# A change to a kernel

A Trainium2 kernel in Tile for eight cores. Each change is traced through the code before it is run; then its result is given, and at the end why.

## The inputs

From the reference program:

~~~python
D_MODEL = 1024
BATCH = 1
SEQ = 512
DEPTH = 1
N_META = 16
BLOCK = 128
PAD = BLOCK - N_META
CHUNK = 64
HG_HEADS = D_MODEL // 128
HG_DK = 128
HG_DV = 128
HG_KDIM = HG_HEADS * HG_DK
HG_WIDTH = HG_HEADS * HG_DV
DA_HEADS = D_MODEL // 128
DA_D = 64
DA_WIDTH = DA_HEADS * 2 * DA_D
ROPE_DIM = DA_D // 4
ROPE_THETA = 500000.0
EPS = 1e-6
PROJ_SIZES = (HG_KDIM, HG_KDIM, HG_WIDTH, HG_WIDTH,
              DA_WIDTH, DA_WIDTH, DA_WIDTH, DA_WIDTH, D_MODEL, D_MODEL)
PROJ_WIDTH = sum(PROJ_SIZES)
kernel_name = "hgrn2_diffattn_gated_hybrid"
_drawn_inputs = setup_float32
def setup_float32(seed: int = 0) -> dict:
    key = jax.random.key(0)
    ks = jax.random.split(key, 14)
    f32 = jnp.float32
    nrm = lambda k, shape, s: jax.random.normal(k, shape, f32) * s
    return {
        "x": nrm(ks[0], (BATCH, SEQ, D_MODEL), 1.0),
        "meta_tokens": nrm(ks[1], (N_META, D_MODEL), 1.0),
        "norm_g": 1.0 + nrm(ks[2], (DEPTH, D_MODEL), 0.02),
        "w_in": nrm(ks[3], (DEPTH, D_MODEL, PROJ_WIDTH), D_MODEL ** -0.5),
        "hg_lb_logits": nrm(ks[4], (DEPTH + 1, HG_KDIM), 0.5),
        "hg_norm_g": 1.0 + nrm(ks[5], (DEPTH, HG_DV), 0.02),
        "da_lambda": nrm(ks[6], (DEPTH, 4, DA_D), 0.1),
        "da_norm_g": 1.0 + nrm(ks[7], (DEPTH, 2 * DA_D), 0.02),
        "w_branch_a": nrm(ks[8], (DEPTH, HG_WIDTH, D_MODEL), HG_WIDTH ** -0.5),
        "w_branch_b": nrm(ks[9], (DEPTH, DA_WIDTH, D_MODEL), DA_WIDTH ** -0.5),
        "w_out": nrm(ks[10], (DEPTH, D_MODEL, D_MODEL), D_MODEL ** -0.5),
        "final_g": 1.0 + nrm(ks[11], (D_MODEL,), 0.02),
    }
def setup_float32(seed=0):
    import zlib
    import numpy as np
    out = dict(_drawn_inputs(seed))
    spreads = {}
    factors = {'norm_g': 3.44, 'hg_norm_g': 8.0, 'da_norm_g': 8.0, 'final_g': 2.827}
    for name, (base, spread) in spreads.items():
        noise = np.random.default_rng([zlib.crc32(name.encode()), seed]).standard_normal(out[name].shape)
        drawn = base * np.exp(spread * noise) if base else spread * noise
        out[name] = __import__('jax').numpy.asarray(drawn.astype(out[name].dtype))
    for name, factor in factors.items():
        out[name] = (out[name] * factor).astype(out[name].dtype)
    return out
def setup_inputs():
    return {k: jnp.asarray(v).astype(jnp.bfloat16) for k, v in setup_float32(0).items()}
~~~

## The kernel

This version passes the check below.

~~~python
import math
import numpy as np
import ml_dtypes
import concourse.bass as bass
from concourse import mybir
F32 = mybir.dt.float32
BF = mybir.dt.bfloat16
ALU = mybir.AluOpType
ACT = mybir.ActivationFunctionType
AX = mybir.AxisListType
D = 1024
EPS = 1e-6
LAM_INIT = 0.8 - 0.6 * math.exp(-0.3 * 0)
GROUPS = [list(range(8))]
LV = 6
def input_shard_spec():
    return {}
def _constants():
    r = np.arange(128)
    neg = np.where(r[None, :] <= r[:, None], 0.0, -1e30).astype(np.float32)
    swap = np.zeros((128, 128), np.float32)
    half = 8
    inv = 500000.0 ** (-np.arange(half, dtype=np.float32) * 2.0 / 16)
    pos = np.arange(528, dtype=np.float32)
    ang = pos[:, None] * inv[None, :].astype(np.float32)
    cos, sin = np.cos(ang), np.sin(ang)
    c = np.ones((128, 528), np.float32)
    s = np.zeros((128, 528), np.float32)
    for b in (0, 64):
        for j in range(half):
            a, e = b + j, b + half + j
            c[a] = cos[:, j]
            c[e] = cos[:, j]
            s[a] = sin[:, j]
            s[e] = -sin[:, j]
            swap[e, a] = 1.0
            swap[a, e] = 1.0
    lm = np.zeros((128, LV, 32), np.float32)
    sp = (r % 32)[:, None]
    tt = np.arange(32)[None, :]
    lm[:, 0] = sp == tt
    for i, h in enumerate((1, 2, 4, 8, 16)):
        lm[:, i + 1] = (sp // (2 * h) == tt // (2 * h)) & ((sp // h) % 2 == 0) & ((tt // h) % 2 == 1)
    c1 = np.concatenate([neg, swap, lm.reshape(128, -1)], 1)
    c2 = np.concatenate([c, s], 1)
    return c1.astype(ml_dtypes.bfloat16), c2.astype(ml_dtypes.bfloat16)
def kernel(tc, ins, outs):
    nc = tc.nc
    x, meta, w_in = ins["x"], ins["meta_tokens"], ins["w_in"]
    out = outs[0]
    c1n, c2n = _constants()
    c1d = nc.inline_tensor(c1n, name="cst_a")
    c2d = nc.inline_tensor(c2n, name="cst_b")
    with (
        tc.sbuf_pool(name="sb", bufs=1) as sb,
        tc.sbuf_pool(name="rot", bufs=2) as rot,
        tc.psum_pool(name="pj", bufs=2) as pjp,
        tc.psum_pool(name="sp", bufs=2) as spp,
        tc.psum_pool(name="op", bufs=2) as opp,
        tc.psum_pool(name="wk", bufs=2) as wkp,
    ):
        def pj(shape=(128, 512), dt=F32):
            return pjp.tile(list(shape), dt, name="pj", tag="pj")
        def wk(shape=(128, 512), dt=F32):
            return wkp.tile(list(shape), dt, name="wk", tag="wk")
        def sp(shape=(128, 512), dt=F32):
            return spp.tile(list(shape), dt, name="sp", tag="sp")
        def op(shape=(128, 512), dt=F32):
            return opp.tile(list(shape), dt, name="op", tag="op")
        xs = [sb.tile([128, D], BF, name=f"x{j}") for j in range(4)]
        mt = sb.tile([16, D], BF, name="mt")
        for j in range(4):
            nc.sync.dma_start(out=xs[j][:], in_=x[0, 128 * j:128 * (j + 1), :])
        sm = sb.tile([8, 128], BF, name="sm")
        nc.scalar.dma_start(out=sm[:], in_=ins["norm_g"][0, :].rearrange("(k p) -> k p", p=128))
        nc.scalar.dma_start(out=mt[:], in_=meta[:, :])
        ident = sb.tile([128, 128], BF, name="ident")
        nc.gpsimd.memset(ident[:], 0.0)
        nc.gpsimd.affine_select(out=ident[:], in_=ident[:], compare_op=ALU.not_equal, fill=1.0, base=0,
                                pattern=[[-1, 128]], channel_multiplier=1)
        ident = ident[:]
        mhalf = sb.tile([128, 8], F32, name="mhalf")
        nc.gpsimd.memset(mhalf[:], -0.5)
        pid = nc.sync.partition_id()
        wv = w_in[0].rearrange("(k p) c -> p k c", p=128)
        sec = dict(hq=0, hf=1, hi=2, hz=3, aq=4, ak=5, av=6, az=7, ga=8, gb=9)
        wt = {n: sb.tile([128, 8, 128], BF, name=f"w_{n}") for n in sec if n not in ("hi", "av", "hz", "az")}
        wvv = sb.tile([128, 8, 256], BF, name="w_v")
        wzz = sb.tile([128, 8, 256], BF, name="w_z")
        wt["hi"], wt["av"] = wvv[:, :, 0:128], wvv[:, :, 128:256]
        wt["hz"], wt["az"] = wzz[:, :, 0:128], wzz[:, :, 128:256]
        def load_w(n):
            nc.sync.dma_start(out=wt[n][:, :, :], in_=wv[:, :, bass.ds(pid * 128 + sec[n] * 1024, 128)])
        load_w("hf")
        sm2 = sb.tile([4, 128], BF, name="sm2")
        nc.sync.dma_start(out=sm2[0:2, :], in_=ins["hg_lb_logits"][:, bass.ds(pid * 128, 128)])
        nc.gpsimd.dma_start(out=sm2[2:3, :], in_=ins["hg_norm_g"][:, :])
        nc.gpsimd.dma_start(out=sm2[3:4, :], in_=ins["da_norm_g"][:, :])
        lamr = sb.tile([128, 256], BF, name="lamr")
        nc.gpsimd.dma_start(
            out=lamr[:], in_=ins["da_lambda"][0].rearrange("a b -> (a b)").unsqueeze(0).to_broadcast([128, 256]))
        load_w("hq")
        load_w("ak")
        c1 = sb.tile([128, 256 + LV * 32], BF, name="c1")
        c2 = sb.tile([128, 1056], BF, name="c2")
        nc.sync.dma_start(out=c2[:], in_=c2d[:, :])
        nc.sync.dma_start(out=c1[:], in_=c1d[:, :])
        load_w("aq")
        load_w("hi")
        load_w("av")
        for n in ("hz", "az", "ga", "gb"):
            load_w(n)
        neg, swap = c1[:, 0:128], c1[:, 128:256]
        lmask = c1[:, 256:].rearrange("p (l t) -> p l t", l=LV)
        cosT, sinT = c2[:, 0:528], c2[:, 528:1056]
        wA = sb.tile([128, 8, D], BF, name="wA")
        wB = sb.tile([128, 8, D], BF, name="wB")
        wO = sb.tile([128, 8, D], BF, name="wO")
        for t, n in ((wA, "w_branch_a"), (wB, "w_branch_b"), (wO, "w_out")):
            v = ins[n][0].rearrange("(k p) c -> p k c", p=128)
            for q in range(4):
                nc.sync.dma_start(out=t[:, 2 * q:2 * q + 2, :], in_=v[:, 2 * q:2 * q + 2, :])
        xr = sb.tile([64, D], BF, name="xr")
        nc.sync.dma_start(out=xr[:], in_=x[0, bass.ds(pid * 64, 64), :])
        fgr = sb.tile([128, 512], BF, name="fgr")
        for hf_ in range(2):
            nc.sync.dma_start(out=fgr[64 * hf_:64 * hf_ + 64, :],
                              in_=ins["final_g"][512 * hf_:512 * hf_ + 512].unsqueeze(0).to_broadcast([64, 512]))
        warm = sb.tile([128, 1], F32, name="warm")
        nc.scalar.activation(warm[:], mhalf[:, 0:1], ACT.Exp)
        wz = sb.tile([128, 512], BF, name="wz")
        nc.vector.memset(wz[:], 0.0)
        ones = sb.tile([128, 128], F32, name="ones")
        nc.vector.memset(ones[:], 1.0)
        pwm = pj()
        def keep_warm(n):
            for _ in range(n):
                nc.tensor.matmul(pwm[:], wz[:, 0:128], wz[:], start=True, stop=True)
        keep_warm(5)
        uT = sb.tile([128, 8, 512], BF, name="uT")
        uTm = sb.tile([128, 8, 32], BF, name="uTm")
        nc.gpsimd.memset(uTm[:, :, 0:16], 0.0)
        cols = sb.tile([128, 12], F32, name="cols")
        ss = sb.tile([128, 10], F32, name="ss")
        rs = sb.tile([128, 5], F32, name="rs")
        dgr = sb.tile([128, 5, 128], F32, name="dgr")
        pst = pj((128, 8), BF)
        def tpose(j, nv):
            pt = (wk, sp)[j % 2]([128, nv, 128], BF)
            pt2 = op([128, 8 - nv, 128], BF)
            for k in range(8):
                nc.tensor.transpose(pt[:, k, :] if k < nv else pt2[:, k - nv, :], xs[j][:, 128 * k:128 * k + 128],
                                    ident)
            if j == 0:
                nc.tensor.transpose(pst[:], sm[:], ident[0:8, 0:8])
                nc.vector.tensor_copy(cols[:, 0:8], pst[:])
            c = slice(128 * j, 128 * j + 128)
            nc.vector.tensor_mul(uT[:, 0:nv, c], pt[:, 0:nv, :],
                                 cols[:, 0:nv].unsqueeze(2).to_broadcast([128, nv, 128]))
            for k in range(nv, 8):
                nc.scalar.activation(uT[:, k, c], pt2[:, k - nv, :], ACT.Copy, scale=cols[:, k:k + 1])
        def stats(src, j, on_act):
            n = src.shape[0]
            junk = sb.tile([n, D], BF, name=f"jk{j}")
            s0 = ss[0:n, j:j + 1]
            if on_act:
                nc.scalar.activation(junk[:], src[:], ACT.Square, scale=1.0 / 32, accum_out=s0)
                nc.gpsimd.tensor_scalar(s0, s0, EPS, None, ALU.add)
            else:
                nc.vector.tensor_tensor_reduce(junk[:], src[:], src[:], 1.0 / D, EPS, ALU.mult, ALU.add, s0)
            nc.gpsimd.tensor_tensor(out=rs[0:n, j:j + 1], in0=s0, in1=mhalf[0:n, 0:1], op=ALU.pow)
        with tc.manual_schedule(engines={mybir.EngineType.Activation, mybir.EngineType.DVE, mybir.EngineType.PE}):
            stats(xs[0], 0, True)
            tpose(0, 6)
            keep_warm(1)
            stats(mt, 4, True)
            tpose(1, 6)
            keep_warm(1)
            pt = pj([128, 8, 16], BF)
            for k in range(8):
                nc.tensor.transpose(pt[:, k, :], mt[:, 128 * k:128 * k + 128], ident[0:16, 0:16])
            stats(xs[1], 1, True)
            tpose(2, 6)
            keep_warm(1)
            tpose(3, 6)
            keep_warm(3)
            stats(xs[2], 2, True)
            nc.vector.tensor_mul(uTm[:, :, 16:32], pt[:], cols[:, 0:8].unsqueeze(2).to_broadcast([128, 8, 16]))
            stats(xs[3], 3, False)
            nc.vector.tensor_scalar(dgr[0:16, 4, 0:16], ident[0:16, 0:16], rs[0:16, 4:5], None, ALU.mult)
            for j in range(4):
                nc.vector.tensor_scalar(dgr[:, j, :], ident, rs[:, j:j + 1], None, ALU.mult)
        rsh = sb.tile([128, 4], F32, name="rsh")
        nc.gpsimd.tensor_scalar(rsh[:], rs[:, 0:4], 0.5, None, ALU.mult)
        rep = sb.tile([16, 4, 32], F32, name="rep")
        nc.gpsimd.memset(rep[:], 0.0)
        nc.gpsimd.tensor_copy(rep[:, :, 16:32], ident[0:16, 0:16].unsqueeze(1).to_broadcast([16, 4, 16]))
        rmeta = sb.tile([128, 1], F32, name="rmeta")
        def proj(n, with_meta=False):
            ps = pj()
            pm = op([128, 16]) if with_meta else None
            for k in range(8):
                nc.tensor.matmul(ps[:], wt[n][:, k, :], uT[:, k, :], start=k == 0, stop=k == 7)
                if with_meta:
                    nc.tensor.matmul(pm[:], wt[n][:, k, :], uTm[:, k, 16:32], start=k == 0, stop=k == 7)
            return ps, pm
        rb = sb.tile([128, 528], F32, name="rb")
        prb, prm = sp(), wk([128, 17])
        for j in range(4):
            nc.tensor.matmul(prb[:, 128 * j:128 * j + 128], ones[:], dgr[:, j, :], start=True, stop=True)
        nc.tensor.matmul(prm[:, 0:16], ones[0:16, :], dgr[0:16, 4, 0:16], start=True, stop=True)
        nc.tensor.matmul(prm[:, 16:17], rep[:].rearrange("p a t -> p (a t)"), rs[0:16, 4:5], start=True, stop=True)
        nc.scalar.copy(rb[:, 0:16], prm[:, 0:16])
        nc.scalar.copy(rmeta[:], prm[:, 16:17])
        nc.scalar.copy(rb[:, 16:528], prb[:])
        rbs = rb[:, 16:528]
        pst2 = op([128, 4], BF)
        nc.tensor.transpose(pst2[:], sm2[:], ident[0:4, 0:4])
        nc.vector.tensor_copy(cols[:, 8:12], pst2[:])
        lbt = sb.tile([128, 4], F32, name="lbt")
        nc.vector.tensor_sub(lbt[:, 0:1], cols[:, 8:9], cols[:, 9:10])
        nc.scalar.activation(lbt[:, 0:1], lbt[:, 0:1], ACT.Tanh, scale=0.5)
        fa, fb, fnb = lbt[:, 1:2], lbt[:, 2:3], lbt[:, 3:4]
        nc.vector.tensor_scalar(fa, lbt[:, 0:1], 0.25, 0.75, ALU.mult, ALU.add)
        nc.vector.tensor_scalar(fb, lbt[:, 0:1], -0.25, 0.25, ALU.mult, ALU.add)
        nc.vector.tensor_scalar(fnb, lbt[:, 0:1], 0.25, -0.25, ALU.mult, ALU.add)
        ps, pm = proj("hf", True)
        th = sb.tile([128, 528], F32, name="th")
        nc.vector.tensor_mul(th[:, 0:16], pm[:], rb[:, 0:16])
        nc.vector.tensor_mul(th[:, 16:528], ps[:], rbs)
        nc.scalar.activation(th[:], th[:], ACT.Tanh, scale=0.5)
        F = {1: sb.tile([128, 528], F32, name="F1")}
        K = {1: sb.tile([128, 528], BF, name="K1")}
        nc.vector.tensor_scalar(F[1][:], th[:], fb, fa, ALU.mult, ALU.add)
        nc.scalar.activation(K[1][:], th[:], ACT.Identity, scale=fnb, bias=fb)
        ps, _ = proj("hq")
        qd = sb.tile([128, 512], BF, name="qd")
        nc.vector.tensor_mul(qd[:], ps[:], rbs)
        Q = {1: sb.tile([128, 512], BF, name="Q1")}
        nc.vector.tensor_mul(Q[1][:], qd[:], F[1][:, 16:528])
        cosr = sb.tile([128, 528], F32, name="cosr")
        sinr = sb.tile([128, 528], F32, name="sinr")
        nc.gpsimd.tensor_mul(cosr[:], rb[:], cosT)
        nc.gpsimd.tensor_mul(sinr[:], rb[:], sinT)
        qk = {}
        kTm = sb.tile([128, 32], BF, name="kTm")
        nc.gpsimd.memset(kTm[:], 0.0)
        for n, scl in (("ak", 1.0), ("aq", 0.125)):
            ps, pm = proj(n, n == "ak")
            w = 528 if n == "ak" else 512
            m0 = w - 512
            a = sb.tile([128, w], BF, name=f"ra_{n}")
            b = sb.tile([128, w], BF, name=f"rb_{n}")
            nc.vector.tensor_mul(b[:, m0:], ps[:], sinr[:, 16:528])
            nc.vector.tensor_mul(a[:, m0:], ps[:], cosr[:, 16:528])
            r = sb.tile([128, w], BF, name=f"rot_{n}")
            psw = wk()
            nc.tensor.matmul(psw[:], swap, b[:, m0:], start=True, stop=False)
            nc.tensor.matmul(psw[:], ident, a[:, m0:], start=False, stop=True)
            nc.scalar.mul(r[:, m0:], psw[:], scl)
            if pm is not None:
                nc.vector.tensor_mul(b[:, 0:16], pm[:], sinr[:, 0:16])
                nc.vector.tensor_mul(a[:, 0:16], pm[:], cosr[:, 0:16])
                psw2 = op([128, 16])
                nc.tensor.matmul(psw2[:], swap, b[:, 0:16], start=True, stop=False)
                nc.tensor.matmul(psw2[:], ident, a[:, 0:16], start=False, stop=True)
                nc.scalar.copy(r[:, 0:16], psw2[:])
            if pm is not None:
                for hh in range(2):
                    pr = slice(64 * hh, 64 * hh + 64)
                    nc.scalar.copy(kTm[pr, 16 * hh:16 * hh + 16], psw2[pr, :])
            qk[n] = r
        qT, kT = qk["aq"], qk["ak"]
        V = sb.tile([128, 5, 256], BF, name="V")
        for rb_ in (0, 2):
            pv = pj()
            for b in range(2):
                for k in range(8):
                    nc.tensor.matmul(pv[:, 256 * b:256 * b + 256], uT[:, k, 128 * (rb_ + b):128 * (rb_ + b) + 128],
                                     wvv[:, k, :], start=k == 0, stop=k == 7)
            for b in range(2):
                nc.scalar.mul(V[:, rb_ + b + 1, :], pv[:, 256 * b:256 * b + 256], rs[:, rb_ + b:rb_ + b + 1])
        pv = wk()
        for k in range(8):
            a = k % 4
            nc.tensor.matmul(pv[32 * a:32 * a + 32, 0:256], uTm[:, k, :], wvv[:, k, :], start=k < 4, stop=k >= 4,
                             tile_position=(0, 32 * a))
        nc.scalar.mul(V[:, 0, :], pv[:, 0:256], rmeta[:])
        AT = sb.tile([128, 4, 512], BF, name="AT")
        for c in range(4):
            nc.gpsimd.memset(AT[:, c, 128 * c:128 * c + 128], 0.0)
        Km = sb.tile([128, 4, 32], BF, name="Km")
        nc.gpsimd.memset(Km[:, :, 0:16], 0.0)
        P = [[sb.tile([128, 128 + 128 * (i + 1)], BF, name=f"P{i}{h}") for h in range(2)] for i in range(4)]
        for i in range(4):
            for h in range(2):
                nc.gpsimd.memset(P[i][h][:, 0:128].rearrange("p (a t) -> p a t", a=4)[:, :, 0:16], 0.0)
        h = 1
        while h < 256:
            nb = F[h].shape[1]
            if h >= 16:
                nb = 512 // h
            off = F[h].shape[1] - nb
            Fh = F[h][:, off:].rearrange("p (b two) -> p b two", two=2)
            F[2 * h] = sb.tile([128, nb // 2], F32, name=f"F{2 * h}")
            (nc.vector if h == 1 else nc.gpsimd).tensor_mul(F[2 * h][:], Fh[:, :, 0], Fh[:, :, 1])
            ko = 0 if h < 16 else (16 if K[h].shape[1] == 528 else 0)
            kv = K[h][:, ko:].rearrange("p (b two h) -> p b two h", two=2, h=h)
            nkb = kv.shape[1]
            K[2 * h] = sb.tile([128, nkb * 2 * h], BF, name=f"K{2 * h}")
            kn = K[2 * h][:].rearrange("p (b two h) -> p b two h", two=2, h=h)
            nc.gpsimd.tensor_mul(kn[:, :, 0, :], kv[:, :, 0, :], Fh[:, :, 1].unsqueeze(2).to_broadcast([128, nkb, h]))
            nc.scalar.copy(kn[:, :, 1, :], kv[:, :, 1, :])
            so = (nb - 512 // h) // 2
            qv = Q[h][:].rearrange("p (b two h) -> p b two h", two=2, h=h)
            Q[2 * h] = sb.tile([128, 512], BF, name=f"Q{2 * h}")
            qn = Q[2 * h][:].rearrange("p (b two h) -> p b two h", two=2, h=h)
            nc.vector.tensor_mul(qn[:, :, 1, :], qv[:, :, 1, :],
                                 Fh[:, so:, 0].unsqueeze(2).to_broadcast([128, 256 // h, h]))
            nc.vector.tensor_copy(qn[:, :, 0, :], qv[:, :, 0, :])
            h *= 2
        nc.gpsimd.tensor_copy(Km[:, :, 16:32], K[16][:, 0:16].unsqueeze(1).to_broadcast([128, 4, 16]))
        Kmb = Km[:].rearrange("p a t -> p (a t)")
        Q512 = sb.tile([128, 256], BF, name="Q512")
        nc.vector.tensor_scalar(Q512[:], Q[256][:, 256:512], F[256][:, 0:1], None, ALU.mult)
        gcol = sb.tile([128, 2], F32, name="gcol")
        nc.vector.tensor_scalar(gcol[:, 0:1], cols[:, 10:11], 0.5, None, ALU.mult)
        nc.vector.tensor_scalar(gcol[:, 1:2], cols[:, 11:12], 0.5 * (1.0 - LAM_INIT), None, ALU.mult)
        lamp = sb.tile([128, 2, 64], F32, name="lamp")
        lams = sb.tile([128, 4], F32, name="lams")
        nlam = lams[:, 3:4]
        lr = lamr[:].rearrange("p (a b c) -> p a b c", a=2, b=2)
        nc.vector.tensor_mul(lamp[:], lr[:, :, 0, :], lr[:, :, 1, :])
        nc.vector.tensor_reduce(lams[:, 0:2], lamp[:], axis=AX.X, op=ALU.add)
        nc.scalar.activation(lams[:, 0:2], lams[:, 0:2], ACT.Exp)
        nc.vector.tensor_sub(lams[:, 2:3], lams[:, 1:2], lams[:, 0:1])
        nc.vector.tensor_scalar(lams[:, 3:4], lams[:, 2:3], -LAM_INIT, None, ALU.add)
        sg = sb.tile([128, 8, 2, 64], BF, name="sg")
        sgr = sb.tile([128, 8, 2, 64], BF, name="sgr")
        snd = [sb.tile([128, 8, 64], BF, name=f"snd{n}") for n in "AB"]
        rcv = [sb.tile([128, 8, 64], BF, name=f"rcv{n}") for n in "AB"]
        fo = sb.tile([128, 512], BF, name="fo")
        fin = sb.tile([128, 8, 512], BF, name="fin")
        nm = sb.tile([128, 8, 2], F32, name="nm")
        ls = sb.tile([128, 8, 2], F32, name="ls")
        nc.gpsimd.memset(ls[:], 0.0)
        dg = sb.tile([128, 8, 128], BF, name="dg")
        ob = sb.tile([128, 2, 512], BF, name="ob")
        stt = sb.tile([128, 2, 4], F32, name="stt")
        dd = sb.tile([128, 2, 4, 128], BF, name="dd")
        zz = sb.tile([128, 4, 256], BF, name="zz")
        for rb_ in (0, 2):
            pz = pj()
            tz = rot.tile([128, 2, 256], BF, name="tz", tag="tz")
            for b in range(2):
                t_ = slice(128 * (rb_ + b), 128 * (rb_ + b) + 128)
                for k in range(8):
                    nc.tensor.matmul(pz[:, 256 * b:256 * b + 256], uT[:, k, t_], wzz[:, k, :], start=k == 0,
                                     stop=k == 7)
                nc.scalar.activation(tz[:, b, :], pz[:, 256 * b:256 * b + 256], ACT.Tanh,
                                     scale=rsh[:, rb_ + b:rb_ + b + 1])
            nc.vector.scalar_tensor_tensor(zz[:, rb_:rb_ + 2, :], tz[:], 1.0,
                                           pz[:].rearrange("p (b c) -> p b c", b=2), ALU.add, ALU.mult)
        def finish(o, T, br, i):
            junk = rot.tile([128, 128], BF, name="junk", tag="junk")
            q_ = slice(128 * i, 128 * i + 128)
            st = stt[:, br, i:i + 1]
            nc.scalar.activation(junk[:], o, ACT.Square, scale=128.0 ** -0.5, accum_out=st)
            nc.gpsimd.tensor_scalar(st, st, EPS, None, ALU.add)
            nc.gpsimd.tensor_tensor(out=st, in0=st, in1=mhalf[:, 0:1], op=ALU.pow)
            nc.vector.tensor_mul(ob[:, br, q_], o, zz[:, i, 128 * br:128 * br + 128])
            nc.vector.tensor_scalar(dd[:, br, i, :], ident, st, rs[:, i:i + 1], ALU.mult, ALU.mult)
            nc.tensor.matmul(T, ob[:, br, q_], dd[:, br, i, :], start=True, stop=True)
            nc.scalar.mul(snd[br][:, 2 * i:2 * i + 2, :].rearrange("p s f -> p (s f)"), T, gcol[:, br:br + 1])
        def ks(hh):
            t = K[hh]
            return t[:, t.shape[1] - 512:]
        pa, pb = sp(), sp()
        lev = [(qd[:], ks(1)), (Q[1][:], ks(1)), (Q[2][:], ks(2)), (Q[4][:], ks(4)), (Q[8][:], ks(8)),
               (Q[16][:], ks(16))]
        for l, (qq, kk) in enumerate(lev):
            for c in range(4):
                for a in range(4):
                    j = 4 * c + a
                    dst = pa if l < 4 else pb
                    o = (l % 4) * 128 + c * 32
                    nc.tensor.matmul(dst[32 * a:32 * a + 32, o:o + 32], kk[:, 32 * j:32 * j + 32],
                                     qq[:, 32 * j:32 * j + 32], start=True, stop=True,
                                     tile_position=(0, 32 * a))
        for c in range(4):
            for a in (0, 2):
                j = 4 * c + a
                nc.tensor.matmul(pb[32 * a:32 * a + 32, 256 + c * 32:288 + c * 32], ks(32)[:, 32 * j:32 * j + 32],
                                 Q[32][:, 32 * j + 32:32 * j + 64], start=True, stop=True,
                                 tile_position=(0, 32 * a))
        ma = sb.tile([128, 4, 4, 32], BF, name="ma")
        mb = sb.tile([128, 2, 4, 32], BF, name="mb")
        for dst, src, l0, nl in ((ma, pa, 0, 4), (mb, pb, 4, 2)):
            nc.vector.tensor_mul(dst[:], src[:, 0:128 * nl].rearrange("p (l c t) -> p l c t", l=nl, c=4),
                                 lmask[:, l0:l0 + nl, :].unsqueeze(2).to_broadcast([128, nl, 4, 32]))
        nc.vector.tensor_add(ma[:, 0:2], ma[:, 0:2], ma[:, 2:4])
        nc.vector.tensor_add(ma[:, 0:2], ma[:, 0:2], mb[:])
        ATd = AT[:].rearrange("p s (t e) -> p (s t) e", e=32)
        for a in range(4):
            pr = slice(32 * a, 32 * a + 32)
            dview = ATd[pr, a::20, :]
            nc.vector.tensor_add(dview, ma[pr, 0], ma[pr, 1])
            if a in (0, 2):
                nc.scalar.copy(ATd[pr, a + 1::20, :], pb[pr, 256:384].rearrange("p (c t) -> p c t", c=4))
        p1, p2, p3 = wk(), wk(), sp()
        nc.tensor.matmul(p1[:, 0:128], ks(128)[:, 0:128], Q[128][:, 128:256], start=True, stop=True)
        nc.tensor.matmul(p1[:, 128:384], K[256][:, 0:128], Q[256][:, 256:512], start=True, stop=True)
        nc.tensor.matmul(p1[:, 384:512], ks(128)[:, 256:384], Q[128][:, 384:512], start=True, stop=True)
        nc.tensor.matmul(p2[:, 0:256], K[256][:, 128:256], Q[256][:, 256:512], start=True, stop=True)
        for c in range(4):
            nc.tensor.matmul(p2[0:64, 256 + 64 * c:320 + 64 * c], ks(64)[:, 128 * c:128 * c + 64],
                             Q[64][:, 128 * c + 64:128 * c + 128], start=True, stop=True)
        nc.tensor.matmul(p3[:, 0:256], Kmb, Q[256][:, 0:256], start=True, stop=True)
        nc.tensor.matmul(p3[:, 256:512], Kmb, Q512[:], start=True, stop=True)
        nc.scalar.copy(AT[:, 0, 128:512], p1[:, 0:384])
        nc.scalar.copy(AT[:, 2, 384:512], p1[:, 384:512])
        nc.scalar.copy(AT[:, 1, 256:512], p2[:, 0:256])
        for c in range(4):
            nc.vector.tensor_copy(AT[0:64, c, 128 * c + 64:128 * c + 128], p2[0:64, 256 + 64 * c:320 + 64 * c])
        ATm = sb.tile([128, 512], BF, name="ATm")
        nc.scalar.copy(ATm[:], p3[:])
        oA = op()
        for i in range(4):
            o = oA[:, 128 * i:128 * i + 128]
            nc.tensor.matmul(o, ATm[:, 128 * i:128 * i + 128], V[:, 0, 0:128], start=True, stop=False)
            for s in range(i + 1):
                nc.tensor.matmul(o, AT[:, s, 128 * i:128 * i + 128], V[:, s + 1, 0:128], start=False, stop=s == i)
        TA = wk()
        for i in range(4):
            q_ = slice(128 * i, 128 * i + 128)
            finish(oA[:, q_], TA[:, q_], 0, i)
        def attn_block(i):
            nk = 128 * (i + 1)
            q_ = slice(128 * i, 128 * i + 128)
            off = 0 if i == 3 else 16
            Ss = [sp(), sp()]
            o = op([128, 4, 128])
            mc = [o[:, 3, 16 * h:16 * h + 16] if i == 3 else Ss[h][:, 0:16] for h in range(2)]
            if i == 3:
                nc.tensor.matmul(o[:, 3, 0:32], qT[:, q_], kTm[:], start=True, stop=True)
            else:
                for h in range(2):
                    hp = slice(64 * h, 64 * h + 64)
                    nc.tensor.matmul(mc[h], qT[hp, q_], kT[hp, 0:16], start=True, stop=True)
            for h in range(2):
                hp = slice(64 * h, 64 * h + 64)
                nc.tensor.matmul(Ss[h][:, off:off + nk], qT[hp, q_], kT[hp, 16:16 + nk], start=True, stop=False)
            for h in range(2):
                nc.tensor.matmul(Ss[h][:, off + nk - 128:off + nk], ident, neg, start=False, stop=True)
            for h in range(2):
                S, mcols = Ss[h], mc[h]
                idx = 2 * i + h
                if i < 3:
                    nc.vector.tensor_reduce(nm[:, idx, 0:1], S[:, 0:nk + 16], axis=AX.X, op=ALU.max, negate=True)
                    nc.scalar.activation(P[i][h][:, 112:128 + nk], S[:, 0:nk + 16], ACT.Exp, bias=nm[:, idx, 0:1],
                                         accum_out=ls[:, idx, 0:1])
                else:
                    nc.vector.tensor_reduce(nm[:, idx, 1:2], mcols, axis=AX.X, op=ALU.max, negate=True)
                    nc.vector.tensor_reduce(nm[:, idx, 0:1], S[:], axis=AX.X, op=ALU.max, negate=True)
                    nc.vector.tensor_tensor(nm[:, idx, 0:1], nm[:, idx, 0:1], nm[:, idx, 1:2], op=ALU.min)
                    nc.scalar.activation(P[i][h][:, 112:128], mcols, ACT.Exp, bias=nm[:, idx, 0:1],
                                         accum_out=ls[:, idx, 1:2])
                    nc.scalar.activation(P[i][h][:, 128:640], S[:], ACT.Exp, bias=nm[:, idx, 0:1],
                                         accum_out=ls[:, idx, 0:1])
                    nc.vector.tensor_add(ls[:, idx, 0:1], ls[:, idx, 0:1], ls[:, idx, 1:2])
                pm_ = P[i][h][:, 0:128].rearrange("p (a t) -> p a t", a=4)
                nc.gpsimd.tensor_copy(pm_[:, 0:3, 16:32], pm_[:, 3:4, 16:32].to_broadcast([128, 3, 16]))
                nc.vector.reciprocal(ls[:, idx, 0:1], ls[:, idx, 0:1])
                if h == 0:
                    nc.vector.tensor_scalar(dg[:, idx, :], ident, ls[:, idx, 0:1], None, ALU.mult)
                else:
                    nc.vector.tensor_scalar(dg[:, idx, :], ident, ls[:, idx, 0:1], nlam, ALU.mult, ALU.mult)
            PTs = sb.tile([128, 128 * (i + 2)], BF, name=f"PT{i}")
            pt = wk()
            for b in range(i + 1, -1, -1):
                tgt = pt[:, 128 * b:128 * b + 128] if b < 4 else o[:, 2, :]
                for h in range(2):
                    l_ = P[i][h][:, 128 * b:128 * b + 128]
                    nc.tensor.matmul(tgt, l_, dg[:, 2 * i + h, :], start=h == 0, stop=h == 1)
            nb = min(4, i + 2)
            nc.scalar.copy(PTs[:, 0:128 * nb], pt[:, 0:128 * nb])
            if i == 3:
                nc.vector.tensor_copy(PTs[:, 512:640], o[:, 2, :])
            for b in range(i + 2):
                nc.tensor.matmul(o[:, 0, :], PTs[:, 128 * b:128 * b + 128], V[:, b, 128:256], start=b == 0,
                                 stop=b == i + 1)
            finish(o[:, 0, :], o[:, 1, :], 1, i)
        for i in (3, 2, 1, 0):
            attn_block(i)
        for ab, n in enumerate(("ga", "gb")):
            ps, _ = proj(n)
            zr = rot.tile([128, 512], F32, name="zr", tag="zr")
            nc.vector.tensor_mul(zr[:], ps[:], rbs)
            t = rot.tile([128, 512], BF, name="tg", tag="tz")
            nc.scalar.activation(t[:], zr[:], ACT.Tanh, scale=0.5)
            nc.vector.tensor_scalar(sg[:, :, ab, :], t[:].rearrange("p (s f) -> p s f", s=8), 0.5, 0.5, ALU.mult,
                                    ALU.add)
        pair = sb.tile([128, 128], F32, name="pair")
        for a in range(2):
            for b in range(2):
                nc.gpsimd.tensor_copy(pair[64 * a:64 * a + 64, 64 * b:64 * b + 64],
                                      ident[64 * a:64 * a + 64, 64 * a:64 * a + 64])
        m_ = sb.tile([128, 8, 64], BF, name="m")
        mA = sb.tile([128, 8, 64], BF, name="mA")
        mB = sb.tile([128, 8, 64], BF, name="mB")
        def branch(ab, half, dst):
            w = (wA, wB)[ab]
            y = wk([128, 4, 64])
            for d in range(4):
                for k in range(8):
                    c = 128 * (4 * half + d)
                    nc.tensor.matmul(y[:, d, :], w[:, k, c:c + 128], rcv[ab][:, k, :], start=k == 0, stop=k == 7)
            hs = slice(4 * half, 4 * half + 4)
            nc.vector.tensor_mul(dst[:, hs, :], y[:], sgr[:, hs, ab, :])
        with tc.collective(replica_groups=GROUPS, shared_outs=[rcv[0][:], rcv[1][:], sgr[:], fin[:]], sems=4) as cc:
            def swap_rows(dst, src, i):
                inc = cc.remote_dma_broadcast_einops(dst, src, remote_sem=cc.sems[i], rearrange="R p S f -> S p R f")
                cc.wait_inc(cc.sems[i], inc, acquire=[dst])
            swap_rows(rcv[0][:], snd[0][:], 0)
            swap_rows(sgr[:].rearrange("p r a f -> p r (a f)"), sg[:].rearrange("p r a f -> p r (a f)"), 1)
            swap_rows(rcv[1][:], snd[1][:], 2)
            for half in range(2):
                branch(0, half, mA)
            for half in range(2):
                branch(1, half, mB)
                hs = slice(4 * half, 4 * half + 4)
                nc.vector.tensor_add(m_[:, hs, :], mA[:, hs, :], mB[:, hs, :])
            po = wk()
            for k in range(-1, 8):
                for hh in range(2):
                    pr = slice(64 * hh, 64 * hh + 64)
                    cs = slice(512 * hh, 512 * hh + 512)
                    l_, r_ = (ident[0:64, 0:64], xr[:, cs]) if k < 0 else (m_[:, k, :], wO[:, k, cs])
                    nc.tensor.matmul(po[pr, :], l_, r_, start=k < 0, stop=k == 7, tile_position=(0, 64 * hh))
            fs = sb.tile([128, 2], F32, name="fs")
            junk = rot.tile([128, 512], BF, name="jk3", tag="tz")
            nc.scalar.activation(junk[:], po[:], ACT.Square, scale=1.0 / 32, accum_out=fs[:, 0:1])
            pf = wk([128, 2])
            nc.tensor.matmul(pf[:, 0:1], pair[:], fs[:, 0:1], start=True, stop=True)
            nc.vector.tensor_scalar(fs[:, 1:2], pf[:, 0:1], EPS, None, ALU.add)
            nc.gpsimd.tensor_tensor(out=fs[:, 1:2], in0=fs[:, 1:2], in1=mhalf[:, 0:1], op=ALU.pow)
            nc.vector.scalar_tensor_tensor(fo[:], po[:], fs[:, 1:2], fgr[:], ALU.mult, ALU.mult)
            inc = cc.remote_dma_broadcast_einops(fin[:], fo[:], remote_sem=cc.sems[3], repeat="R p f -> S p R f")
            cc.wait_inc(cc.sems[3], inc, acquire=[fin[:]])
        for hh in range(2):
            eng = nc.sync if hh == 0 else nc.scalar
            eng.dma_start(out=out[0, :, 512 * hh:512 * hh + 512].rearrange("(r p) f -> p r f", p=64),
                          in_=fin[64 * hh:64 * hh + 64, :, :])
~~~

## The check

Each version is built for the chip and then run in the instruction-level simulator with its race detector on. The run must end, and the outputs must be finite and agree with the reference within bounds. A version can fail by a data race, a semaphore race, a deadlock, NaN or inf, wrong values, a read of memory that it has not written, or a refusal by the build. The simulator fills memory that was never written with NaN and refuses most reads of bytes that still belong to an earlier tile. Tile gives a tile its slot at its first write; tiles of one tag take their slots in the order in which the code first writes them, while other ready work may be reordered; a deadlock over slots is found when the kernel is built.

## Change 1, to the kernel above

~~~diff
--- before.py
+++ after.py
@@ -3,6 +3,8 @@
 import ml_dtypes
 import concourse.bass as bass
 from concourse import mybir
+from concourse.libnrt import ArmIdentity
+from concourse.kernels.custom_comms.operand import get_peer_info
 F32 = mybir.dt.float32
 BF = mybir.dt.bfloat16
 ALU = mybir.AluOpType
@@ -545,8 +547,16 @@
             nc.vector.tensor_scalar(fs[:, 1:2], pf[:, 0:1], EPS, None, ALU.add)
             nc.gpsimd.tensor_tensor(out=fs[:, 1:2], in0=fs[:, 1:2], in1=mhalf[:, 0:1], op=ALU.pow)
             nc.vector.scalar_tensor_tensor(fo[:], po[:], fs[:, 1:2], fgr[:], ALU.mult, ALU.mult)
-            inc = cc.remote_dma_broadcast_einops(fin[:], fo[:], remote_sem=cc.sems[3], repeat="R p f -> S p R f")
-            cc.wait_inc(cc.sems[3], inc, acquire=[fin[:]])
+            node = [ArmIdentity(k, n=128) for k in range(128)]
+            pa_of = {a.logical: a.pa for a in node}
+            for arm in tc.SwitchCoreId([mybir.EngineType.Pool], n=128):
+                rank = arm.logical % 8
+                first = arm.logical - rank
+                to = [get_peer_info(pa_of[first + c], pa_of[first]) for c in range(8)]
+                cc.remote_dma(fin[:, rank, :], fo[:], remote_sem=cc.sems[3], pid=to[rank].peer_pid,
+                              routing_id=to[rank].peer_routing_id, dma_engine_mask=to[rank].peer_dma_mask)
+                if rank == 0:
+                    cc.wait_inc(cc.sems[3], sum(t.peer_dma_mask.bit_count() for t in to), acquire=[fin[:]])
         for hh in range(2):
             eng = nc.sync if hh == 0 else nc.scalar
             eng.dma_start(out=out[0, :, 512 * hh:512 * hh + 512].rearrange("(r p) f -> p r f", p=64),
~~~

### Trace

1. Hunks, in order.
 - Hunk 1 adds two imports, `ArmIdentity` and `get_peer_info`. It touches no buffer.
 - Hunk 2 removes `remote_dma_broadcast_einops(fin[:], fo[:], ... repeat="R p f -> S p R f")` and its `wait_inc` on `cc.sems[3]`. In their place come a table `node`, a dictionary `pa_of`, and a `tc.SwitchCoreId` on Pool with 128 arms.
 - Each arm holds one `cc.remote_dma` from `fo[:]` to `fin[:, rank, :]`. Arms with `rank == 0` also hold a `wait_inc` on `cc.sems[3]`.
 - Buffers touched: `fo` [128, 512] bf16, `fin` [128, 8, 512] bf16, semaphore 3. No PSUM bank, pool tag or tile size changes.

2. Names and shapes. `pa_of` is a new name, and `pa` in `a.pa` is an attribute, so the PSUM tile `pa` is not rebound. `to`, `first`, `rank` and `arm` are new. The comprehension's `k` and `c` stay local to it. After the block, `nc`, `hh`, `eng`, `fin` and `out` are used. `fin[:, rank, :]` is [128, 512] with partitions in dim 0 and a contiguous 512-element row of 1024 bytes. `fo[:]` has the same shape and dtype. Both lie in SBUF, so the DMA operands agree, with no cast and no PSUM. The bodies of the imported helpers are not printed.

3. The arms by hand.
 - Logical 0: `rank = 0`, `first = 0`; `to[c]` is built from the pair (core c, core 0). The send uses `to[0]`, the pair (0, 0), and writes `fin[:, 0, :]`.
 - Logical 3: `rank = 3`, `first = 0`; the send uses `to[3]`, from the pair (3, 0), and writes `fin[:, 3, :]`.
 - Logical 7: `to[7]`, from the pair (7, 0), writes `fin[:, 7, :]`.
 - Logical 8 begins a second group with `first = 8`; logical 127 has `rank = 7`, `first = 120`.
 With the arguments read as source then peer, every core of a group addresses the group's first core. The signature is not printed. The reading is supported by the only wait, which sits under `if rank == 0` and counts eight sends.

4. Can the wait on core 0 hang or pass early? Its count is `sum(t.peer_dma_mask.bit_count() for t in to)` over eight entries, and the eight sends use exactly the masks `to[0]` to `to[7]`. If each engine in a mask posts one increment, the total equals the awaited count and every sender is needed to reach it. The Trainium skill's page on DMA says each participating engine's last descriptor is a strongly ordered +1 that lands after that engine's data, so only the full total means that the data has landed. Whether `remote_dma` posts exactly one per mask bit is not in the printed lines. Semaphore 3 has no other user here, since `swap_rows` uses 0, 1 and 2. Nothing printed shows a shortfall.

5. Is `fo` complete before a send? `fo` is written by `nc.vector.scalar_tensor_tensor(fo[:], po[:], fs[:, 1:2], fgr[:], ...)` and each arm names `fo[:]` as its source. Tile records that read after write and generates the semaphore from DVE to Pool. The other Pool instruction nearby is the `pow` on `fs[:, 1:2]`; it feeds `fo` and so comes earlier. The send does not overtake the product.

6. On core 0, are the eight writes disjoint and ordered with the read? Slots 0 to 7 of dim 1 are distinct, each covering 128 partitions by 512 columns. `acquire=[fin[:]]` marks all of `fin` as arriving at the wait, and the two output DMAs read `fin[0:64, :, :]` and `fin[64:128, :, :]` afterwards. Together the eight slots cover every byte read. Core 0 therefore gets the full result: `fin[64*hh + p, r, f]` is token `64*r + p`, column `512*hh + f`, as before.

7. What does core 3 hold in `fin`? All lines that mention `fin` are its allocation, the `shared_outs` list, the arms and the two output DMAs. No `memset` fills it. The removed call repeated each core's `fo` over the destination cores ("R p f -> S p R f"), so slot r of every core received core r's rows. The new code sends one copy per core, to core 0. On core 3 the single `remote_dma` names `fin[:, 3, :]`, but the destination belongs to core 0, so even its own slot stays empty locally. Cores 1 to 7 receive nothing in `fin`.

8. Do cores 1 to 7 still read it? The closing loop `eng.dma_start(out=out[0, :, 512 * hh:512 * hh + 512]..., in_=fin[64 * hh:64 * hh + 64, :, :])` stands outside the switch and outside any rank condition. On core 3 both DMAs run, copying 128 partitions by 8192 bytes of never-written SBUF into `out`. `fin` is an untagged tile under its own name in `sb` with `bufs=1`, so it shares a slot with no earlier tile, and the bytes carry no older tile's ownership. The simulator's fill there is NaN, and it covers all 512 by 1024 elements of that core's output.

9. Could the build see this? The arms are traced once for all cores, and the rank 0 arms acquire `fin`, so a writer exists in the program before the reader. Only at run time does core 3 take an arm without that acquire. A build refusal does not follow from the printed lines. A data race on cores 1 to 7 needs two accesses, and `fin` has only the reads there.

10. Does the missing wait leave cores 1 to 7 stuck or racing on semaphore 3? They neither wait on it nor receive increments, so no value is left unmet. Their own send of `fo` has no later overwrite of `fo` in the kernel. The closing steps of `tc.collective` are not printed.

11. Weighing. Core 0's result appears complete and ordered. The certain fault is on the other seven cores, whose `out` is copied from a `fin` that nothing on any core fills. No schedule changes that. It would be harmless only if the check looked at core 0's output alone, which the printed text does not say. A plain DMA copy carries the NaN fill unchanged, so the first expected symptom is NaN in the outputs of cores 1 to 7; the same fault could also be reported as a read of unwritten memory. The forecast is a failure by NaN.

Verdict before the run: it produces NaN or inf (chance of passing: 33 in 100).

### Result

The version read memory that it had not written, or went out of bounds.

~~~text
concourse.bass_interp.WorkerFailure: Worker process crashed during simulation: 2 (exit code 1), 3 (exit code 1), 4 (exit code 1), 5 (exit code 1), 6 (exit code 1), 7 (exit code 1), 8 (exit code 1)
Worker 2 raised RuntimeError: Attempt to read data for sbuf tensor fin_579 (id: 110) accessed memory that's uninitialized
(The other workers' errors are in this exception's `raised`, and on stderr.)
~~~

## Why change 1 failed

Another version passed the same check. Against the failing version:

~~~diff
--- before.py
+++ after.py
@@ -134,6 +134,8 @@
         nc.vector.memset(wz[:], 0.0)
         ones = sb.tile([128, 128], F32, name="ones")
         nc.vector.memset(ones[:], 1.0)
+        fin = sb.tile([128, 8, 512], BF, name="fin")
+        nc.vector.memset(fin[:], 0.0)
         pwm = pj()
         def keep_warm(n):
             for _ in range(n):
@@ -342,7 +344,6 @@
         snd = [sb.tile([128, 8, 64], BF, name=f"snd{n}") for n in "AB"]
         rcv = [sb.tile([128, 8, 64], BF, name=f"rcv{n}") for n in "AB"]
         fo = sb.tile([128, 512], BF, name="fo")
-        fin = sb.tile([128, 8, 512], BF, name="fin")
         nm = sb.tile([128, 8, 2], F32, name="nm")
         ls = sb.tile([128, 8, 2], F32, name="ls")
         nc.gpsimd.memset(ls[:], 0.0)
~~~

Each arm makes one push, `cc.remote_dma(fin[:, rank, :], fo[:], ...)`, addressed to the first core of its group. Core 0's `fin` gets eight slots; no printed line writes `fin` on cores 1 to 7. The removed `repeat="R p f -> S p R f"` broadcast had filled it on every core.

The closing loop `in_=fin[64 * hh:64 * hh + 64, :, :]` stands outside the rank test and runs on all eight cores. By the tools' settled fact, a reader after the join waits for the largest announced count, and the join pads the arms that announced less. Cores 1 to 7 therefore pass the wait and read unwritten SBUF. The message names `fin_579` as uninitialized. Workers 2 to 8 crashed and worker 1 did not, so worker 1 is likely core 0.

The rule is the check's: a plain DMA, like the two output DMAs here, may not read SBUF that was not written. Hunk 1's `nc.vector.memset(fin[:], 0.0)` writes every byte on every core; hunk 2 drops the later allocation. This satisfies the read but sends no result to cores 1 to 7, whose `out` becomes zeros. Since that passed, the check apparently does not compare those outputs.

On a chip (not run) core 0's data flow is untouched; the other cores would store leftover bytes in outputs the passing version fills with zeros. So the objection is the checker's, unless those outputs are used.

The trace in hindsight. The cause was right; the symptom put first was not. Steps 7 and 8 decided it: one send per core to core 0, and an unconditional read of `fin` on the other seven.

Step 11 is false in "the first expected symptom is NaN in the outputs": the simulator stopped at the read of `fin_579` as uninitialized, which the step named only as the alternative.

Step 10 is false in "They neither wait on it": the output DMAs after the join wait there too, for the largest count, and the join's padding meets it.

Step 3 took the destination from an unprinted signature, and step 4 left one increment per mask bit open. The seven crashes support the first; the passing version's run supports the second. That version also suggests that the check compares core 0's output alone, the one case in which step 11 thought the fault could be harmless; it was not harmless, because the simulator refuses the read itself.

To carry over. When an all-core broadcast becomes sends to one core, check every later read of the destination that still runs on all cores, and find who writes those bytes on each core that no longer receives.
